# A change to a kernel

A Trainium2 kernel in Tile. Each change is traced through the code before it is run; then its result is given, and at the end why.

## The inputs

From the reference program:

~~~python
D_MODEL = 1024
BATCH = 1
SEQ = 2048
DEPTH = 1
DEC_BATCH = 8
DEC_SEQ = 4
PAST_LEN = 8192
PAGE_SIZE = 128
D_SSM = 512
SSM_GROUP = 16
N_GROUPS = D_SSM // SSM_GROUP
STATE_DIM = 64
N_HEADS = 8
N_KV = 2
HEAD_DIM = 64
Q_GROUP = N_HEADS // N_KV
D_ATTN = N_HEADS * HEAD_DIM
KV_DIM = N_KV * HEAD_DIM
WINDOW = 128
BLOCK = WINDOW
D_FF = 2816
CONV_W = 3
LN_EPS = 1e-5
ALPHA = (2 * DEPTH) ** 0.25
BETA = (8 * DEPTH) ** -0.25
D_IN = D_SSM + D_ATTN + 2 * KV_DIM + 2 * D_MODEL
SPLITS = [D_SSM, D_SSM + D_ATTN, D_SSM + D_ATTN + KV_DIM, D_SSM + D_ATTN + 2 * KV_DIM, D_SSM + D_ATTN + 2 * KV_DIM + D_MODEL]
kernel_name = 'hybrid_s5_swa_sink_convglu_deepnorm_step'
~~~

The reference program's inputs, by name, type and shape:

~~~text
x_prompt: float32 [1, 2048, 1024]
x_sample: float32 [8, 4, 1024]
cache_k_win: float32 [1, 8, 128, 2, 64]
cache_v_win: float32 [1, 8, 128, 2, 64]
state_ssm_re: float32 [1, 8, 32, 64]
state_ssm_im: float32 [1, 8, 32, 64]
state_ffn_conv: float32 [1, 8, 2, 2816]
w_in: float32 [1, 1024, 3328]
ssm_lam_re: float32 [1, 32, 64]
ssm_lam_im: float32 [1, 32, 64]
ssm_log_dt: float32 [1, 32]
ssm_b_re: float32 [1, 32, 64, 16]
ssm_b_im: float32 [1, 32, 64, 16]
ssm_c_re: float32 [1, 32, 16, 64]
ssm_c_im: float32 [1, 32, 16, 64]
ssm_d: float32 [1, 512]
w_glu: float32 [1, 512, 2048]
attn_sinks: float32 [1, 8]
w_attn_br: float32 [1, 512, 1024]
w_o: float32 [1, 1024, 1024]
ln1_g: float32 [1, 1024]
ln1_b: float32 [1, 1024]
w_up: float32 [1, 1024, 5632]
conv_w: float32 [1, 3, 2816]
conv_b: float32 [1, 2816]
w_down: float32 [1, 2816, 1024]
ln2_g: float32 [1, 1024]
ln2_b: float32 [1, 1024]
~~~

## The kernel

This version passes the check below. Parts that the changes do not touch are left out, as marked.

~~~python
import math
from contextlib import ExitStack
import concourse.bass as bass
import concourse.tile as tile
from concourse import mybir
from concourse._compat import with_exitstack
F32 = mybir.dt.float32
F32R = mybir.dt.float32r
I32 = mybir.dt.int32
AF = mybir.ActivationFunctionType
OP = mybir.AluOpType
PSUM = bass.MemoryType.PSUM
DRAM = bass.MemoryType.DRAM
DM, SEQ, TB = 1024, 2048, 512
NBLK = SEQ // TB
SPB = 1
DFF, NF = 2816, 22
NS = 32
WIN = 128
NEG = -1.0e30
ALPHA = 2.0 ** 0.25
SLOTS = 61
FU = 2
GROUPS = ((0, 12), (12, 22))
# ... lines 25 to 35 stand in the diff
GELU_A = 0.044715
GELU_S = math.sqrt(2.0 / math.pi)
def fills(fn):
    fn.fills = True
    return fn
class Background:
    def __init__(self):
        self.now = 0
        self.todo = []
        self.n = 0
    def add(self, at, fn, order=0):
        self.todo.append((self.now + at, -order, self.n, getattr(fn, "fills", False), fn))
        self.n += 1
    def chain(self, at, stages, gap=1):
        for i, fn in enumerate(stages):
            for f in fn if isinstance(fn, tuple) else (fn,):
                if f is not None:
                    self.add(at + i * gap, f, i)
    def tick(self):
        due = sorted((x for x in self.todo if x[0] <= self.now), key=lambda x: (x[3], x[0], x[1], x[2]))
        self.todo = [x for x in self.todo if x[0] > self.now]
        self.now += 1
        for x in due:
            x[4]()
    def drain(self):
        while self.todo:
            self.tick()
@with_exitstack
def tile_hybrid_layer(ctx: ExitStack, tc: tile.TileContext,
                      x_prompt, x_sample, cache_k, cache_v, st_re, st_im, st_conv,
                      w_in, lam_re, lam_im, log_dt, b_re, b_im, c_re, c_im, d_skip,
                      w_glu, sinks, w_br, w_o, ln1_g, ln1_b, w_up, conv_w, conv_b, w_down, ln2_g, ln2_b,
                      y_p, y_s, kwin_p, vwin_p, kwin_s, vwin_s, re_p, im_p, re_s, im_s, conv_p, conv_s):
    nc = tc.nc
    V, A, G, T, SP = nc.vector, nc.scalar, nc.gpsimd, nc.tensor, nc.sync
    const = ctx.enter_context(tc.tile_pool(name="const", bufs=1))
    pool = ctx.enter_context(tc.tile_pool(name="act", bufs=1))
    wp = ctx.enter_context(tc.tile_pool(name="wts", bufs=1))
    small = ctx.enter_context(tc.tile_pool(name="small", bufs=1))
    psum = ctx.enter_context(tc.tile_pool(name="psum", bufs=1, space=PSUM))
    dram = ctx.enter_context(tc.tile_pool(name="dram", bufs=1, space=DRAM))
    ctx.enter_context(tc.manual_schedule())
    cnt = [0]
    def uid(s):
        cnt[0] += 1
        return f"{s}_{cnt[0]}"
    def S(name, cols=512, dt=F32):
        return pool.tile([128, cols], dt, name=uid(name), tag="s", bufs=SLOTS)
    def P(name="ps", shape=(128, 512)):
        return psum.tile(list(shape), F32, name=uid(name), tag="p", bufs=8)
    def sm(name, cols, bufs=8):
        return small.tile([128, cols], F32, name=uid(name), tag=f"sm{cols}", bufs=bufs)
    def act(out, in_, func=AF.Identity, scale=1.0, bias=0.0, **kw):
        if func is AF.Identity and not isinstance(bias, bass.AP) and bias == 0.0 and not isinstance(scale, bass.AP):
            A.activation(out, in_, AF.Copy, scale=scale, **kw)
        else:
            A.activation(out, in_, func, scale=scale, bias=bias, **kw)
    def stt(out, a, s, b, op0, op1, eng=V, **kw):
        eng.scalar_tensor_tensor(out, a, s, b, op0=op0, op1=op1, **kw)
    def tt(out, a, b, op, eng=V):
        eng.tensor_tensor(out, a, b, op=op)
    def ts(out, a, s1, s2=None, op0=OP.mult, op1=None, eng=V):
        if op1 is None:
            eng.tensor_scalar(out, a, s1, None, op0=op0)
        else:
            eng.tensor_scalar(out, a, s1, s2, op0=op0, op1=op1)
    def u_cols(w, r0, kk, c0, m):
        return lambda t: [(t.rearrange("p (k m) -> p k m", k=kk),
                           w[r0:r0 + 128 * kk, c0:c0 + m].rearrange("(k p) m -> p k m", p=128))]
    def unit_src(key):
        k = key[0]
        if k == "u":
            return u_cols(w_in, key[1] * 256, 2, 0, 512)
        if k == "k":
            return u_cols(w_in, 0, 8, 1024, 128)
        if k == "v":
            return u_cols(w_in, 0, 8, 1152, 128)
        if k == "q":
            return lambda t: [(t.rearrange("p (k h m) -> p k h m", k=8, h=2)[:, :, h, :],
                               w_in[:, 512 + h * 256 + key[1] * 64:512 + h * 256 + key[1] * 64 + 64]
                               .rearrange("(k p) m -> p k m", p=128)) for h in range(2)]
        if k == "gs":
            return u_cols(w_in, 0, 8, 1280 + key[1] * 128, 128)
        if k == "ga":
            return u_cols(w_in, 0, 8, 2304 + key[1] * 128, 128)
        if k == "glu":
            return lambda t: [(t.rearrange("p (k h m) -> p k h m", k=4, h=2)[:, :, h, :],
                               w_glu[:, h * DM + key[1] * 128:h * DM + key[1] * 128 + 128]
                               .rearrange("(k p) m -> p k m", p=128)) for h in range(2)]
        if k == "br":
            return lambda t: [(t[64 * h:64 * h + 64].rearrange("p (k m) -> p k m", k=4),
                               w_br[256 * h:256 * h + 256, key[1] * 256:key[1] * 256 + 256]
                               .rearrange("(k p) m -> p k m", p=64)) for h in range(2)]
        if k == "wo":
            return u_cols(w_o, key[2] * 256, 2, key[1] * 512, 512)
        if k == "ua":
            return u_cols(w_up, 0, 8, key[1] * 128, 128)
        if k == "ug":
            return u_cols(w_up, 0, 8, DFF + key[1] * 128, 128)
        if k == "dn":
            return u_cols(w_down, (GROUPS[key[1]][0] + 2 * key[3]) * 128, 2, key[2] * 512, 512)
        raise KeyError(key)
    order = []
    for b in range(NBLK):
        order += [("u", i) for i in range(4)] + [("k",), ("v",)]
# ... lines 141 to 149 stand in the diff
                order += [("ua", f), ("ug", f)]
            order += [("dn", g, h, i) for h in range(2) for i in range((f1 - f0) // 2)]
    class Weights:
        def __init__(self):
            self.raw, self.ready = {}, {}
            self.pos = self.dmas = self.splits = 0
        def load_to(self, n):
            while self.dmas < min(n, len(order)):
                t = wp.tile([128, 1024], F32, name=uid("wr"), tag="wr", bufs=3)
                for d, s in unit_src(order[self.dmas])(t):
                    SP.dma_start(d, s)
                self.raw[self.dmas] = t
                self.dmas += 1
        def split_to(self, n, eng=None):
            while self.splits < min(n, len(order)):
                t = self.raw.pop(self.splits)
                hi = wp.tile([128, 1024], F32R, name=uid("wh"), tag="wh", bufs=4)
                lo = wp.tile([128, 1024], F32R, name=uid("wl"), tag="wl", bufs=4)
                act(hi, t)
                e = eng or (G if self.splits % 3 == 2 and self.splits > 24 else V)
                tt(lo, t, hi.bitcast(F32), OP.subtract, eng=e)
                self.ready[self.splits] = (hi, lo)
                self.splits += 1
        def ahead(self):
            self.load_to(self.pos + 4)
            self.split_to(self.pos + 3)
        def order_key(self):
            return order[self.pos - 1] if self.pos else None
        def get(self, key, held=0):
            assert order[self.pos] == key, (order[self.pos], key)
            i = self.pos
            self.pos += 1
            self.load_to(i + 4)
            self.split_to(i + min(3, 4 - held))
            return self.ready.pop(i)
    W = Weights()
    bg = Background()
    def ws_unit(hi, lo, kk, xh, xl, cols, psl=None, late=False, part=(0, None)):
        psl = psl or [P() for _ in cols]
        ops = [(k, w, x) for k in range(kk) for w, x in ((hi, xh), (hi, xl), (lo, xh))]
        if late:
            ops = ([(k, hi, xh) for k in range(kk)] + [(k, lo, xh) for k in range(kk)]
                   + [(k, hi, xl) for k in range(kk)])
        for i, (k, w, x) in list(enumerate(ops))[part[0]:part[1]]:
            for ps, (c0, n) in zip(psl, cols):
                T.matmul(ps[:, :n], w[:, k, :], x[k][:, c0:c0 + n], start=(i == 0), stop=(i == len(ops) - 1))
        return psl
    def tok_mm(ps, ah, al, wh, wl, first, last, m):
        T.matmul(ps[:m], ah, wh, start=first, stop=False)
        T.matmul(ps[:m], ah, wl, start=False, stop=False)
        T.matmul(ps[:m], al, wh, start=False, stop=last)
    def sample_mm(ps, a, wh, wl, first, last):
# ... lines 202 to 206 left out
    def wide(n):
        t = [S("sp", 512, F32R) for _ in range((n + 7) // 8)]
# ... lines 209 to 247 left out
        ps = P()
# ... lines 249 to 256 left out
    for ct in range(4):
        for n in TABS:
            tabs[n, ct] = dram.tile([128, 512], F32, name=f"tab_{n}_{ct}")
# ... lines 260 to 266 left out
    def ssm_tables():
# ... lines 268 to 275 left out
        for r, src in enumerate((b_re, b_im)):
            SP.dma_start(bl4[:, r], src.rearrange("(a g) p c -> (g p) a c", g=2))
        cl = S("cl")
        for r, src in enumerate((c_re, c_im)):
# ... lines 280 to 432 left out
        def tile_steps(ct):
            A0, A1 = 4 * ct, 4 * ct + 4
# ... lines 435 to 438 left out
            def repeated(m, r, n):
                v = m[r][:, ct * 128:(ct + 1) * 128].rearrange("p (a c) -> p a c", c=16)
# ... lines 441 to 448 left out
            def into():
# ... lines 450 to 452 left out
                D.br = [S("brep"), S("brep")]
                for r in range(2):
                    act(xwv[r][:, :, 3, :], repeated(bm, r, 1)[:, :, 0, :])
                    act(D.br[r].rearrange("p (a s c) -> p a s c", s=4, c=16), repeated(bm, r, 4))
                cmul1(xwv[0][:, :, 0:3, :], xwv[1][:, :, 0:3, :], bm, pw3, 3,
                      D.s[:, 0:384].rearrange("p (a s c) -> p a s c", s=3, c=16))
            def out():
# ... lines 460 to 462 left out
                for r, nm in enumerate(("cr", "ci")):
                    made[nm, ct] = D.cw[r]
                    bg.add(2, lambda d=tabs[nm, ct], t=D.cw[r]: SP.dma_start(d, t))
            @fills
            def products():
                for r, nm in enumerate(("xr", "xi")):
# ... lines 469 to 473 left out
                    made[nm, ct] = o
                    bg.add(2, lambda d=tabs[nm, ct], t=o: SP.dma_start(d, t))
                D.ps = P()
                psv = D.ps.rearrange("p (a g t c) -> p a g t c", a=4, g=2, t=4)
                c0 = [c_[:, ct * 128:(ct + 1) * 128] for c_ in (cm[0], cneg)]
                for a in range(4):
                    for r in range(2):
                        T.matmul(psv[:, a, :, 0, :], D.br[r][:, a * 128:(a + 1) * 128], c0[r][:, a * 32:(a + 1) * 32],
                                 start=(r == 0), stop=(r == 1))
                    for r in range(2):
                        T.matmul(psv[:, a, :, 1:4, :], D.br[r][:, a * 128:(a + 1) * 128],
                                 D.cw[r].rearrange("p (a g t c) -> p a g t c", a=4, g=2, t=4)[:, a, :, 0:3, :],
                                 start=(r == 0), stop=(r == 1))
            def same():
# ... lines 488 to 497 left out
                made["tp", ct] = tp
                bg.add(2, lambda: SP.dma_start(tabs["tp", ct], tp))
                D.__dict__.clear()
            def phases():
# ... lines 502 to 514 left out
                made["er", ct], made["ei", ct] = er, ei
                bg.add(3, lambda: SP.dma_start(tabs["er", ct], er))
                bg.add(3, lambda: SP.dma_start(tabs["ei", ct], ei))
            return [into, out, products, same], phases
        steps = [(1, c_transposed)]
        gen = parameters()
        for i in range(5):
            steps.append((2 + i, lambda: next(gen, None)))
        steps.append((6, first_phases))
        for ct in range(4):
            fs, ph = tile_steps(ct)
            steps += [(CT0[ct] + i, f) for i, f in zip(TS, fs)]
            steps.append((CT0[ct] + TP, ph))
        return steps
# ... lines 529 to 531 left out
    def x_load(B, halves=(0, 1)):
# ... lines 533 to 538 left out
        if B.sp:
# ... lines 540 to 554 left out
        ps = P()
        for i in range(n):
            T.matmul(ps[:, 0:128], ident, mask[:, 0, :], start=True, stop=True)
    def x_split(B, k):
        if B.sp and k == 0:
            B.xs = wide(8)
        ps = P()
# ... lines 562 to 564 left out
        hi, lo = S("xh", 544, F32R), S("xl", 544, F32R)
        act(hi[:, 0:512], ps)
        tt(lo[:, 0:512], ps, hi[:, 0:512].bitcast(F32), OP.subtract)
        if B.sp:
            p2 = P()
            transpose_to(p2[:, 0:32], B.xin[4, h][0:32, c * 128:(c + 1) * 128], 32)
            act(hi[:, 512:544], p2[:, 0:32])
            act(B.xs[k][:, 0:32], p2[:, 0:32])
            tt(lo[:, 512:544], p2[:, 0:32], hi[:, 512:544].bitcast(F32), OP.subtract)
            tt(B.xs[k][:, 32:64], p2[:, 0:32], hi[:, 512:544].bitcast(F32), OP.subtract)
        B.xh[k], B.xl[k] = hi, lo
    def split(B, src, scale=None, name="z", own=None):
        n = 512 if own is not None else B.n
        hi, lo = S(name + "h", 544, F32R), S(name + "l", 544, F32R)
        if scale is None:
            act(hi[:, 0:n], src[:, 0:n])
            tt(lo[:, 0:n], src[:, 0:n], hi[:, 0:n].bitcast(F32), OP.subtract)
        else:
            act(hi[:, 0:n], src[:, 0:n], scale=scale)
            stt(lo[:, 0:n], src[:, 0:n], scale, hi[:, 0:n].bitcast(F32), OP.mult, OP.subtract)
# ... lines 585 to 588 left out
        return hi, lo
    def ssm_chain(B, ct):
        C = Blk()
        C.t = {}
        def load(names):
            for n in names:
                if B.b == 0:
                    C.t[n] = made.pop((n, ct))
                else:
                    C.t[n] = S("tb" + n)
                    SP.dma_start(C.t[n], tabs[n, ct])
        def load_in():
            load(("xr", "xi", "er", "ei"))
        def load_out():
            load(("cr", "ci", "tp"))
        @fills
        def s0():
            ps = P()
            for a in range(4):
                g = 8 * ct + 2 * a
                transpose_to(ps[:, a * 128:(a + 1) * 128], uT[:, g:g + 2].rearrange("p g s c -> p (g s c)"), 128)
            C.u = S("uP", 544)
            C.w = 136 if B.sp else 128
            C.uv = C.u[:, 0:4 * C.w].rearrange("p (a k) -> p a k", a=4)
            act(C.uv[:, :, 0:128], ps.rearrange("p (a k) -> p a k", a=4))
            if B.sp:
                ps = P()
                for a in range(4):
                    transpose_to(ps[:, a * 8:(a + 1) * 8], B.usT[ct][0:8, a * 128:(a + 1) * 128], 8)
                act(C.uv[:, :, 128:136], ps[:, 0:32].rearrange("p (a k) -> p a k", a=4))
        na = 1 if B.sp else 2
        @fills
        def s1():
            C.x = []
            for h in range(4 // na):
                ps = P()
                xv = ps[:, 0:2 * na * C.w].rearrange("p (a r k) -> p a r k", a=na, r=2)
                for a in range(na):
                    for r, n in enumerate(("xr", "xi")):
# ... lines 628 to 633 left out
        def s2():
            C.m = []
            if B.sp:
                C.xs = sm("xs", 64, 4)
                xs = C.xs.rearrange("p (r a k) -> p a r k", r=2, a=4)
            for h in range(2):
# ... lines 640 to 642 left out
                for i in range(0, 2, na):
# ... lines 644 to 646 left out
                    if B.sp:
# ... lines 648 to 651 left out
        def s3():
            for h in range(2):
                t1, t2, v1, v2 = C.m[h]
                for a in range(2):
                    gp = 4 * ct + 2 * h + a
# ... lines 657 to 659 left out
        def s4():
            C.h = []
            for h in range(2):
# ... lines 663 to 665 left out
                gp = 4 * ct + 2 * h
# ... lines 667 to 675 left out
        def s5():
# ... lines 677 to 684 left out
            C.y = ps
            if B.sp:
                ps = P()
                ops = ((lambda a: C.uv[:, a, 128:136], "tp"), (lambda a: B.h0[:, 0, 4 * ct + a, :], "cr"),
                       (lambda a: B.h0[:, 1, 4 * ct + a, :], "ci"))
                for i, (lhs, n) in enumerate(ops):
                    for a in range(4):
                        T.matmul(ps[32 * a:32 * a + 8, 0:128], lhs(a), C.t[n][:, a * 128:(a + 1) * 128],
                                 start=(i == 0), stop=(i == 2))
                C.ysp = ps
        def s6():
            C.yk = S("yk")
            act(C.yk.rearrange("p (t g c) -> p g t c", t=4, c=16), C.y.rearrange("p (g t c) -> p g t c", t=4, c=16))
            if B.sp:
                C.yks = S("yks")
                for a in range(4):
                    act(C.yks[0:8].rearrange("p (t a g c) -> p a g t c", t=4, a=4, g=2)[:, a],
                        C.ysp[32 * a:32 * a + 8, 0:128].rearrange("p (g t c) -> p g t c", t=4, c=16))
                sl = slice(4 * ct, 4 * ct + 4)
                h0, hn = B.h0, B.hn
                f = lambda r: a4[:, r, sl][:, :, None].to_broadcast([128, 4, 8])
                t1 = sm("hs", 32, 2)[:, :].rearrange("p (a b) -> p a b", a=4)
                for r in range(2):
                    xs = C.xs[:, r * 32:(r + 1) * 32].rearrange("p (a b) -> p a b", a=4)
                    tt(t1, h0[:, r, sl, :], f(0), OP.mult)
                    tt(hn[:, r, sl, :], t1, xs, OP.add)
                    tt(t1, h0[:, 1 - r, sl, :], f(1), OP.mult)
                    tt(hn[:, r, sl, :], hn[:, r, sl, :], t1, OP.add if r else OP.subtract)
        @fills
        def s7():
            ps = P()
            for t in range(4):
                transpose_to(ps[:, t * 128:(t + 1) * 128], C.yk[:, t * 128:(t + 1) * 128], 128)
            C.yt = ps
            if B.sp:
                ps = P()
                for t in range(4):
                    transpose_to(ps[:, t * 8:(t + 1) * 8], C.yks[0:8, t * 128:(t + 1) * 128], 8)
                C.yts = ps
        def s8():
            n = B.n
            y = S("y", 544)
            act(y[:, 0:512].rearrange("p (k t) -> p t k", t=4), C.yt.rearrange("p (t k) -> p t k", t=4))
            if B.sp:
                act(y[:, 512:544], C.yts[:, 0:32])
            q = S("yq", 544)
            act(q[:, 0:n], y[:, 0:n], AF.Square)
            stt(q[:, 0:n], q[:, 0:n], 1.0 / GELU_A, y[:, 0:n], OP.add, OP.mult)
            C.yy, C.q = y, q
        def s9():
            n, y, q = B.n, C.yy, C.q
            act(q[:, 0:n], q[:, 0:n], AF.Tanh, scale=GELU_S * GELU_A)
# ... lines 737 to 743 stand in the diff
        mk = mask[:, 2:4] if first else mask[:, 0:2]
        mk = mk.rearrange("p a k -> p (a k)")
        @fills
        def a0():
            C.s = [P(), P()]
            for j in range(4):
                o = C.s[j // 2][:, (j % 2) * 256:(j % 2) * 256 + 256]
                q = B.q[j][kv][:, qb * 128:(qb + 1) * 128]
                ks = slice(qb * 128, qb * 128 + 256)
                T.matmul(o, q, kh[kv][:, ks], start=True, stop=False)
                T.matmul(o, q, kl[kv][:, ks], start=False, stop=True)
        def a1():
            C.p = [S("pp"), S("pp")]
            C.nm = sm("nm", 4)
            for j in range(4):
                h = 4 * kv + j
                V.tensor_tensor_reduce(out=C.p[j // 2][:, (j % 2) * 256:(j % 2) * 256 + 256],
                                       in0=C.s[j // 2][:, (j % 2) * 256:(j % 2) * 256 + 256], in1=mk,
                                       scale=-0.125, scalar=nsk[:, h:h + 1], op0=OP.add, op1=OP.min,
                                       accum_out=C.nm[:, j:j + 1])
            C.es = sm("es", 4)
            tt(C.es, C.nm, sk[:, 4 * kv:4 * kv + 4], OP.add)
        def a2():
            C.sum = sm("su", 4)
            for j in range(4):
                o = C.p[j // 2][:, (j % 2) * 256:(j % 2) * 256 + 256]
                act(o, o, AF.Exp, scale=-1.0, bias=C.nm[:, j:j + 1], accum_out=C.sum[:, j:j + 1])
            act(C.es, C.es, AF.Exp)
            tt(C.sum, C.sum, C.es, OP.add)
            V.reciprocal(C.sum, C.sum)
        def a3():
            for j in range(4):
                o = C.p[j // 2][:, (j % 2) * 256:(j % 2) * 256 + 256]
                ts(o, o, C.sum[:, j:j + 1], eng=G)
        @fills
        def a4_():
            C.t = [P(), P()]
            for kt in range(2):
                for j in range(4):
                    o = (j % 2) * 256 + kt * 128
                    transpose_to(C.t[kt][:, j * 128:(j + 1) * 128], C.p[j // 2][:, o:o + 128], 128)
            B.pt[qb, kv] = [S("pt"), S("pt")]
            for kt in range(2):
                act(B.pt[qb, kv][kt], C.t[kt])
            C.__dict__.clear()
        @fills
        def a6():
            if kv == 1:
                B.ops[qb] = P()
                for h in range(2):
                    r = slice(64 * h, 64 * h + 64)
                    pt = B.pt.pop((qb, h))
# ... lines 796 to 809 left out
    def sample_consts(B):
        B.h0 = small.tile([128, 2, 16, 8], F32, name="h0", tag="h0", bufs=1)
        B.hn = small.tile([128, 2, 16, 8], F32, name="hn", tag="hn", bufs=1)
        hl_, sl = S("h0l"), S("sl")
        for r, src in enumerate((st_re, st_im)):
# ... lines 815 to 819 left out
        for i, (r0, n) in enumerate(parts):
# ... lines 821 to 831 left out
        B.ms = small.tile([128, 192], F32, name="msm", tag="msm", bufs=1)
# ... lines 833 to 837 left out
        B.srow = small.tile([128, 2, 2], F32, name="srow", tag="srow", bufs=1)
        B.qs = small.tile([128, 8, 4, 4], F32, name="qs", tag="qs", bufs=1)
        B.kvs = small.tile([128, 2, 32], F32, name="kvs", tag="kvs", bufs=1)
# ... lines 841 to 844 left out
        ps = P()
# ... lines 846 to 853 left out
        ps = P()
        for i, (r0, n) in enumerate(parts):
            transpose_to(ps[:, r0:r0 + n], cl[0:n, i * 128:(i + 1) * 128], n)
        act(csi.rearrange("p b j f -> p (b j f)"), ps[:, 0:352])
    def sample_chain(B):
# ... lines 859 to 872 left out
        def c1():
# ... lines 874 to 887 left out
            for i, dst in enumerate((kwin_s, vwin_s)):
# ... lines 889 to 892 left out
        def c2():
            st = [P(), P()]
            for b in range(8):
                for kv in range(2):
                    r = slice(64 * kv, 64 * kv + 64)
                    T.matmul(st[kv][:, b * 16:b * 16 + 16], C.kt[b // 4][r, (b % 4) * 128:(b % 4) * 128 + 128],
                             B.qs[r, b].rearrange("p j t -> p (j t)"), start=True, stop=True)
            for kv in range(2):
                r = slice(64 * kv, 64 * kv + 64)
                T.matmul(st[kv][0:32, 128:256], B.kvs[r, 0, :], B.qs[r].rearrange("p b j t -> p (b j t)"),
                         start=True, stop=True)
            C.a, C.b = S("sa"), S("sb")
            for kv in range(2):
                act(C.a[:, kv * 128:(kv + 1) * 128], st[kv][:, 0:128])
                act(C.b[0:32, kv * 128:(kv + 1) * 128], st[kv][0:32, 128:256])
        @fills
        def c4():
# ... lines 910 to 913 left out
            C.p = S("sp")
# ... lines 915 to 940 left out
        def c8():
# ... lines 942 to 957 left out
            for j in range(4):
                if j not in B.oh:
                    B.oh[j], B.ol[j] = S("oh", 544, F32R), S("ol", 544, F32R)
                hi = B.oh[j][:, 512:544].rearrange("p (t b) -> p t b", t=4)
                lo = B.ol[j][:, 512:544].rearrange("p (t b) -> p t b", t=4)
                act(hi, ov[:, j])
                tt(lo, ov[:, j], hi.bitcast(F32), OP.subtract)
            B.ready += 1
            C.__dict__.clear()
        return [c0, None, c1, c2, c4, c6, c8]
    def sample_state_out(B):
        for r, dst in enumerate((re_s, im_s)):
# ... lines 970 to 975 left out
    def ln_part(B, i, h):
        m = rows(B, i)
        if h == 0:
            B.st[i] = small.tile([128, 2, 6], F32, name=uid("st"), tag="st", bufs=6)
        V.bn_stats(B.st[i][:m, h, :], B.z[i][h][:m, 0:512])
    def ln_stats(B, i):
        m = rows(B, i)
        st = B.st.pop(i)
        mv = sm("mv", 2)
        rs = sm("rs", 2)
        V.bn_aggr(mv[:m], st[:m])
# ... lines 987 to 1024 left out
    def ln2_last(B, i):
        st, mv, rs, z = B.st.pop(i), sm("mv", 2), sm("rs", 2), B.z.pop(i)
        V.bn_aggr(mv, st)
# ... lines 1028 to 1034 left out
    def new_block(b):
        B = Blk()
        B.b, B.t0, B.sp, B.last = b, b * TB, b == SPB, b == NBLK - 1
        B.n = 544 if B.sp else 512
        B.ready = 0
        B.cols = [(0, 256), (256, 288)] if B.sp else [(0, 512)]
        B.nt = 5 if B.sp else 4
        B.xh, B.xl, B.gyh, B.gyl, B.oh, B.ol, B.ops, B.pt = {}, {}, {}, {}, {}, {}, {}, {}
        B.q, B.st, B.xin, B.xk = {}, {}, {}, {}
        return B
    def body(B, nxt):
        n, cols = B.n, B.cols
        segs = [(i, c0, min(c, 512 - c0)) for i, (c0, c) in enumerate(cols)]
        ups = [P() for _ in range(B.nt)]
        for i in range(4):
            hi, lo = (w.rearrange("p (k m) -> p k m", k=2) for w in W.get(("u", i), 0 if B.b else max(0, 3 - i)))
            for kk in range(2):
# ... lines 1052 to 1055 left out
                for s in range(4):
                    tok_mm(ups[s], B.xh[k][:, s:512:4], B.xl[k][:, s:512:4], hi[:, kk], lo[:, kk],
                           k == 0, k == 7, 128)
                if B.sp:
                    sample_mm(ups[4], B.xs[k], hi[:, kk], lo[:, kk], k == 0, k == 7)
            if i == 3:
                for s in range(4):
                    (act if s % 2 else V.tensor_copy)(uT[:, :, s, :], ups[s].rearrange("p (g c) -> p g c", c=16))
                if B.sp:
# ... lines 1065 to 1068 left out
                    B.usT = [S("usT") for ct in range(4)]
                    def spread():
                        for ct in range(4):
                            for s in range(4):
                                SP.dma_start(B.usT[ct][0:8].rearrange("p (g s c) -> p g s c", s=4, c=16)[:, :, s, :],
                                            us[8 * s:8 * s + 8, ct * 128:(ct + 1) * 128]
# ... lines 1075 to 1078 left out
        def full(key, kk=8):
            hi, lo = (w.rearrange("p (k m) -> p k m", k=kk) for w in W.get(key))
            ps = ws_unit(hi, lo, kk, B.xh, B.xl, cols)
# ... lines 1082 to 1086 left out
            V.tensor_copy(vt[:, 0, :], vt[:, 4, :])
        ps = full(("k",))
        for i, c0, c in segs:
            sl = slice(128 + c0, 128 + c0 + c)
            for h in range(2):
                for r in range(2):
                    act(kh[h][64 * r:64 * r + 64, sl], ps[i][64 * h:64 * h + 64, 0:c])
            for h in range(2):
                r = slice(64 * h, 64 * h + 64)
                for o in (r, slice(64 - 64 * h, 128 - 64 * h)):
                    tt(kl[h][o, sl], ps[i][r, 0:c], kh[h][r, sl].bitcast(F32), OP.subtract)
        if B.last:
            kx = S("kx")
            act(kx[:, 0:128], ps[0][:, 384:512])
        if B.sp:
            act(B.kvs[:, 0, :], ps[1][:, 256:288])
        bg.tick()
        ps = full(("v",))
        vr = S("vr", 544)
        for i, c0, c in segs:
            act(vr[:, c0:c0 + c], ps[i][:, 0:c])
        if B.sp:
            act(B.kvs[:, 1, :], ps[1][:, 256:288])
        @fills
        def value_rows():
            ps = P()
            for i in range(4):
                transpose_to(ps[:, i * 128:(i + 1) * 128], vr[:, i * 128:(i + 1) * 128], 128)
            act(vt[:, 1:5, :].rearrange("p a d -> p (a d)"), ps)
        bg.add(1, value_rows)
        bg.tick()
        def query(j):
            ps = full(("q", j))
            B.q[j] = [S("q", 512, F32R) for _ in range(2)]
            for i, c0, c in segs:
                for h in range(2):
                    r, o = (slice(64 * x, 64 * x + 64) for x in (h, 1 - h))
                    act(B.q[j][h][r, c0:c0 + c], ps[i][r, 0:c])
                for h in range(2):
                    r, o = (slice(64 * x, 64 * x + 64) for x in (h, 1 - h))
                    tt(B.q[j][h][o, c0:c0 + c], ps[i][r, 0:c], B.q[j][h][r, c0:c0 + c].bitcast(F32), OP.subtract)
            if B.sp:
                act(B.qs[:, :, j, :], ps[1][:, 256:288].rearrange("p (t b) -> p b t", t=4))
            bg.tick()
        if B.b:
            for j in range(4):
                query(j)
        if B.last:
            t = S("kwo")
            ps = P()
            transpose_to(ps[:, 0:128], kx[:, 0:128], 128)
            act(t[:, 0:128], ps[:, 0:128])
            G.dma_start(kwin_p.rearrange("w h d -> w (h d)"), t[:, 0:128])
            G.dma_start(vwin_p.rearrange("w h d -> w (h d)"), vt[:, 4, :])
        def attention(at):
# ... lines 1142 to 1148 stand in the diff
        for j in range(8):
            if B.b == 0 and j == QP:
                for i in range(4):
                    query(i)
                attention(TA)
            ps = full(("gs", j))
            t = S("gs", 544)
            for p_, (c0, c) in zip(ps, cols):
                act(t[:, c0:c0 + c], p_[:, 0:c], AF.Tanh, scale=0.5)
            gs.append(t)
            bg.tick()
        ta = {}
        def gate_a(j):
            ps = full(("ga", j))
            t = S("ta", 544)
            for p_, (c0, c) in zip(ps, cols):
# ... lines 1165 to 1181 stand in the diff
                act(t[:, c0:c0 + c], b_[:, 0:c], AF.Tanh, scale=0.5)
                stt(t[:, c0:c0 + c], t[:, c0:c0 + c], 1.0, a_[:, 0:c], OP.add, OP.mult)
            stt(gs[j][:, 0:n], gs[j][:, 0:n], 1.0, t[:, 0:n], OP.add, OP.mult)
            bg.tick()
        B.gyh.clear()
        B.gyl.clear()
        if B.sp:
            sample_state_out(B)
        B.z = {}
# ... lines 1191 to 1199 stand in the diff
                j = 2 * jj + h
                ps = ws_unit(hi[:, :, h], lo[:, :, h], 4, B.oh, B.ol, cols)
                if h:
                    W.ahead()
                t = ta.pop(j)
                for p_, (c0, c) in zip(ps, cols):
                    stt(t[:, c0:c0 + c], t[:, c0:c0 + c], 1.0, p_[:, 0:c], OP.add, OP.mult)
                stt(t[:, 0:n], gs[j][:, 0:n], 0.5, t[:, 0:n], OP.mult, OP.add)
                mh[j], ml[j] = split(B, t, 0.5, "mg", ms[j])
                gs[j] = None
            bg.tick()
            if jj == 2:
                for i in range(B.nt):
                    z = [S("xr"), S("xr")]
                    for h in range(2):
                        sl = slice(h * 512, (h + 1) * 512)
                        if i < 4:
                            SP.dma_start(z[h], x_prompt[B.t0 + i * 128:B.t0 + (i + 1) * 128, sl])
                        else:
                            for t in range(4):
                                SP.dma_start(z[h][8 * t:8 * t + 8], x_sample[:, t, sl])
                    B.z[i] = z
        B.xh.clear()
        B.xl.clear()
        B.oh.clear()
        B.ol.clear()
        B.q.clear()
        bg.drain()
        def wo_mm(ps, i, hi, lo, k0):
            m = rows(B, i)
            c0 = i * 128
            for kk in range(2):
                k = k0 + kk
                if i == 4:
                    sample_mm(ps, ms[k], hi[:, kk], lo[:, kk], k == 0, k == 7)
                else:
                    tok_mm(ps, mh[k][:, c0:c0 + m], ml[k][:, c0:c0 + m], hi[:, kk], lo[:, kk], k == 0, k == 7, m)
        def lower_rows(z, ps, m):
            if m == 32:
                tt(z[:32, 0:512], z[:32, 0:512], ps[32:64], OP.add)
        def wo_evict(ps, i, h):
            m = rows(B, i)
            z = B.z[i][h]
            stt(z[:m, 0:512], z[:m, 0:512], ALPHA, ps[:m], OP.mult, OP.add)
            lower_rows(z, ps, m)
            ln_part(B, i, h)
        g1t, b1t = bcast(ln1_g, "g1t"), bcast(ln1_b, "b1t")
        acc = [P() for _ in range(B.nt)]
        for i in range(4):
            hi, lo = (w.rearrange("p (k m) -> p k m", k=2) for w in W.get(("wo", 0, i)))
            for t in range(B.nt):
                wo_mm(acc[t], t, hi, lo, 2 * i)
            bg.tick()
        W.load_to(W.pos + 4)
        W.split_to(W.pos + 3)
        for t in range(B.nt):
            if t == 4:
                W.split_to(W.pos + 4)
            wo_evict(acc[t], t, 0)
        acc = {}
        four = [[w.rearrange("p (k m) -> p k m", k=2) for w in W.get(("wo", 1, i), i)] for i in range(4)]
        x1h = {k: S("x1h", 544, F32R) for k in range(8)}
        x1l = {k: S("x1l", 544, F32R) for k in range(8)}
        tps = {}
        scales = {}
        def ln_scale(i):
            scales[i] = ln_stats(B, i)
        def ln1(i):
            m = rows(B, i)
            rs = scales.pop(i)
            z = B.z[i]
            act(z[1][:m, 0:512], z[1][:m, 0:512], AF.Identity, scale=rs[:m, 0:1], bias=rs[:m, 1:2])
            ts(z[0][:m, 0:512], z[0][:m, 0:512], rs[:m, 0:1], rs[:m, 1:2], op0=OP.mult, op1=OP.add)
        def x1_transpose(i):
            m = rows(B, i)
            for k in range(8):
                src = B.z[i][k // 4][:m, (k % 4) * 128:(k % 4) * 128 + 128]
                if i == 4:
                    if k == 0:
# ... lines 1279 to 1291 left out
        def x1_evict(half):
# ... lines 1293 to 1298 left out
            f = [S("x1f") for _ in range(4)]
# ... lines 1300 to 1324 left out
        for t in ([0, 4, 1] if B.sp else [0, 1]):
# ... lines 1326 to 1331 left out
        if B.sp:
# ... lines 1333 to 1350 left out
        if B.sp:
            for fn in x1_evict(2):
                fn()
# ... lines 1354 to 1358 left out
        def ffn_tail(f, pa, meanwhile):
            ae = S("ae", 544)
            G.tensor_copy(ae[:, 0:2], cc[:, :, f])
            for i, c0, c in segs:
                act(ae[:, 2 + c0:2 + c0 + c], pa[i][:, 0:c])
# ... lines 1364 to 1369 left out
            if B.sp:
# ... lines 1371 to 1373 left out
                act(ex[:, 16:48], pa[1][:, 256:288])
# ... lines 1375 to 1386 left out
        def ffn_gate(f, pg, meanwhile):
            c_ = fst.c
            for p_, (c0, c) in zip(pg, cols):
# ... lines 1390 to 1393 left out
        def first_units():
            units = [(n_, f) for f in range(2) for n_ in ("ua", "ug")]
            w = [[x.rearrange("p (k m) -> p k m", k=8) for x in W.get(key, i)] for i, key in enumerate(units)]
            if B.sp:
                halves = cols
# ... lines 1399 to 1405 left out
            def half0(i, late=False, part=(0, None)):
                if not B.sp and v0[i] is None:
                    pv_[i] = [P()]
                    v0[i], v1[i] = pv_[i][0][:, 0:256], pv_[i][0][:, 256:512]
                ws_unit(*w[i], 8, x1h, x1l, halves[0:1], v0[i:i + 1], late=late, part=part)
            def half1(i, late=False):
                if B.sp:
                    v1[i] = P()
                    pv_[i] = [v0[i], v1[i]]
                ws_unit(*w[i], 8, x1h, x1l, halves[1:2], v1[i:i + 1], late=late)
# ... lines 1416 to 1422 left out
            for i in (2, 3):
                if i == FU:
                    x1_transpose(2)
                    x1_transpose(3)
                    for fn in x1_evict(1):
                        fn()
# ... lines 1429 to 1436 left out
        for g, (f0, f1) in enumerate(GROUPS):
            if B.sp:
                hs.update(zip(range(f0, f1), wide(f1 - f0)))
            if g == 1 and nxt is not None and nxt.sp:
                steps = sample_consts(nxt)
                for at in (1, 6, 9):
                    bg.add(at, lambda: next(steps, None))
            if g == 0:
                first_units()
            for f in range(f0 or 2, f1):
                wa = [w.rearrange("p (k m) -> p k m", k=8) for w in W.get(("ua", f))]
                pa = ws_unit(*wa, 8, x1h, x1l, cols)
                ffn_tail(f, pa, W.ahead)
                bg.tick()
                wg = [w.rearrange("p (k m) -> p k m", k=8) for w in W.get(("ug", f))]
                pg = ws_unit(*wg, 8, x1h, x1l, cols)
                hh[f], hl[f] = ffn_gate(f, pg, W.ahead)
                bg.tick()
            if g == 1:
                x1h.clear()
                x1l.clear()
# ... lines 1458 to 1499 left out
                if outer:
                    four = [get(nu - 4 + i, i) for i in range(4)]
                    for t in range(B.nt):
                        for i in range(4):
                            dn_mm(t, nu - 4 + i, four[i])
                        dn_evict(t)
                        ln2_last(B, t)
                    del four
            hh.clear()
            hl.clear()
            hs.clear()
        if nxt is not None:
            nxt.tb = bg.now
        if not B.last:
            for t in range(B.nt):
                n0, n1, n2 = ln2_chain(B, t)
                bg.add(0, n0)
                bg.add(t, n1)
                bg.add(t + 1, n2)
    def last_states():
        ps = P()
        for r in range(2):
            transpose_to(ps[0:16, r * 128:(r + 1) * 128], hc[:, r, :], 128)
        t = S("hco")
        act(t[0:16, 0:256], ps[0:16, 0:256])
        for r, dst in enumerate((re_p, im_p)):
            G.dma_start(dst.rearrange("(a g) p -> a (g p)", g=2), t[0:16, r * 128:(r + 1) * 128])
        ps = P()
        transpose_to(ps[0:44, 0:128], cc.rearrange("p j f -> p (j f)"), 128)
        t = S("cco")
        act(t[0:44, 0:128], ps[0:44, 0:128])
        G.dma_start(conv_p.rearrange("j (f p) -> (j f) p", p=128), t[0:44, 0:128])
        co = conv_s.rearrange("b j (f p) -> (b j f) p", p=128)
        cs2 = cso.rearrange("p b j f -> p (b j f)")
        for r0, m in ((0, 128), (128, 128), (256, 96)):
            ps = P()
            transpose_to(ps[0:m, 0:128], cs2[:, r0:r0 + m], 128)
            t = S("cso")
            act(t[0:m, 0:128], ps[0:m, 0:128])
            G.dma_start(co[r0:r0 + m], t[0:m, 0:128])
    B = new_block(0)
    x_quarter(B, 0)
    W.load_to(1)
    x_quarter(B, 1)
    W.load_to(2)
    x_load(B, (1,))
    W.load_to(3)
    vector_loads()
    x_split(B, 0)
    x_split(B, 1)
    warm_up(10)
    for at, step in ssm_tables():
        bg.add(at, step)
# ... lines 1553 to 1564 stand in the diff
    bg.drain()
_INS = ['x_prompt', 'x_sample', 'cache_k_win', 'cache_v_win', 'state_ssm_re', 'state_ssm_im', 'state_ffn_conv',
        'w_in', 'ssm_lam_re', 'ssm_lam_im', 'ssm_log_dt', 'ssm_b_re', 'ssm_b_im', 'ssm_c_re', 'ssm_c_im', 'ssm_d',
        'w_glu', 'attn_sinks', 'w_attn_br', 'w_o', 'ln1_g', 'ln1_b', 'w_up', 'conv_w', 'conv_b', 'w_down',
        'ln2_g', 'ln2_b']
_OUTS = [(1, 2048, 1024), (8, 4, 1024), (1, 1, 128, 2, 64), (1, 1, 128, 2, 64), (1, 8, 128, 2, 64),
         (1, 8, 128, 2, 64), (1, 1, 32, 64), (1, 1, 32, 64), (1, 8, 32, 64), (1, 8, 32, 64),
         (1, 1, 2, 2816), (1, 8, 2, 2816)]
def build(nc):
    aps = {}
    shapes = {'x_prompt': (1, 2048, 1024), 'x_sample': (8, 4, 1024), 'cache_k_win': (1, 8, 128, 2, 64),
              'cache_v_win': (1, 8, 128, 2, 64), 'state_ssm_re': (1, 8, 32, 64), 'state_ssm_im': (1, 8, 32, 64),
              'state_ffn_conv': (1, 8, 2, 2816), 'w_in': (1, 1024, 3328), 'ssm_lam_re': (1, 32, 64),
              'ssm_lam_im': (1, 32, 64), 'ssm_log_dt': (1, 32), 'ssm_b_re': (1, 32, 64, 16),
              'ssm_b_im': (1, 32, 64, 16), 'ssm_c_re': (1, 32, 16, 64), 'ssm_c_im': (1, 32, 16, 64),
              'ssm_d': (1, 512), 'w_glu': (1, 512, 2048), 'attn_sinks': (1, 8), 'w_attn_br': (1, 512, 1024),
              'w_o': (1, 1024, 1024), 'ln1_g': (1, 1024), 'ln1_b': (1, 1024), 'w_up': (1, 1024, 5632),
              'conv_w': (1, 3, 2816), 'conv_b': (1, 2816), 'w_down': (1, 2816, 1024), 'ln2_g': (1, 1024),
              'ln2_b': (1, 1024)}
    args = []
    for name in _INS:
        ap = nc.dram_tensor(f"in_{name}", shapes[name], F32, kind="ExternalInput").ap()
        args.append(ap if name == 'x_sample' else ap[0])
    for i, shape in enumerate(_OUTS):
        ap = nc.dram_tensor(f"out_{i}", shape, F32, kind="ExternalOutput").ap()
        for _ in range({0: 1, 1: 0, 2: 2, 3: 2, 6: 2, 7: 2, 10: 2}.get(i, 1)):
            ap = ap[0]
        args.append(ap)
    with tile.TileContext(nc) as tc:
        tile_hybrid_layer(tc, *args)
def kernel(**inputs):
    import numpy as np
    import concourse.bacc as bacc
    from concourse.bass_utils import run_bass_kernel_spmd
    nc = bacc.Bacc("TRN2", target_bir_lowering=False, num_devices=1)
    build(nc)
    arrays = {f"in_{name}": np.ascontiguousarray(inputs[name]) for name in _INS}
    r = run_bass_kernel_spmd(nc, [arrays], core_ids=[0])
    return tuple(r.results[0][f"out_{i}"] for i in range(len(_OUTS)))
~~~

## The check

Each version is built for the chip and then run in the instruction-level simulator with its race detector on. The run must end, and the outputs must be finite and agree with the reference within bounds. A version can fail by a data race, a semaphore race, a deadlock, NaN or inf, wrong values, a read of memory that it has not written, or a refusal by the build. The simulator fills memory that was never written with NaN and refuses most reads of bytes that still belong to an earlier tile. Tile gives a tile its slot at its first write; tiles of one tag take their slots in the order in which the code first writes them, while other ready work may be reordered; a deadlock over slots is found when the kernel is built.

## Change 1, to the kernel above

~~~diff
--- before.py
+++ after.py
@@ -25,11 +25,9 @@
 CT0 = (7, 9, 10, 11)
 TS, TP, TC = (0, 1, 3, 4), 3, 4
 TA = 1
-ST = (2, 3, 5, 6)
-ST1 = (2, 3, 5, 6)
+ST = (2, 5, 7, 10)
 AT = 1
-AT1 = 1
-AS = 7
+AS = 9
 AS0 = 5
 SC = 9
 QP = 8
@@ -141,9 +139,7 @@
         gq = [("gs", j) for j in range(8)]
         at = 0 if b else QP
         order += gq[:at] + [("q", j) for j in range(4)] + gq[at:]
-        order += [("ga", j) for j in range(8) if b == 0] + [("glu", j) for j in range(8)]
-        for jj in range(4):
-            order += [("ga", j) for j in (2 * jj, 2 * jj + 1) if b] + [("br", jj)]
+        order += [("ga", j) for j in range(8)] + [("glu", j) for j in range(8)] + [("br", jj) for jj in range(4)]
         order += [("wo", h, i) for h in range(2) for i in range(4)]
         for g, (f0, f1) in enumerate(GROUPS):
             for f in range(f0, f1):
@@ -737,7 +733,9 @@
             stt(y[:, 0:n], q[:, 0:n], 1.0, y[:, 0:n], OP.add, OP.mult)
             B.gyh[ct], B.gyl[ct] = split(B, y, 0.5, "gy")
             C.__dict__.clear()
-        return [load_in, None, s0, s1, s2, (load_out, s3), s4, s5, s6, s7, s8, s9]
+        if B.b == 0:
+            return [load_in, load_out], [s0, s1, s2, s3, s4, None, s5, s6, s7, s8, s9]
+        return [], [load_in, None, s0, None, s1, s2, (load_out, s3), s4, None, s5, s6, s7, s8, s9]
     def attn_chain(B, qb, kv):
         C = Blk()
         first = B.b == 0 and qb == 0
@@ -1142,7 +1140,7 @@
             for i in range(8):
                 bg.chain(at + ((AS if B.b else AS0) * i) // 5, attn_chain(B, i // 2, i % 2))
         if B.b:
-            attention(AT1 if B.sp else AT)
+            attention(AT)
         if B.sp:
             bg.chain(SC, sample_chain(B))
         gs = []
@@ -1165,17 +1163,18 @@
                 act(t[:, c0:c0 + c], p_[:, 0:c], AF.Tanh, scale=0.5)
             ta[j] = t
             bg.tick()
-        if B.b == 0:
-            if QP == 8:
-                for i in range(4):
-                    query(i)
-                attention(TA)
-            for j in range(8):
-                gate_a(j)
+        if B.b == 0 and QP == 8:
+            for i in range(4):
+                query(i)
+            attention(TA)
+        for j in range(8):
+            gate_a(j)
         for j in range(8):
             hi, lo = (w.rearrange("p (k h m) -> p k h m", k=4, h=2) for w in W.get(("glu", j)))
-            pa = ws_unit(hi[:, :, 0], lo[:, :, 0], 4, B.gyh, B.gyl, cols)
-            pb = ws_unit(hi[:, :, 1], lo[:, :, 1], 4, B.gyh, B.gyl, cols)
+            pa, pb = ([P() for _ in cols] for _ in range(2))
+            for part in ((0, 9), (9, 12)) if j == 0 else ((0, 12),):
+                for h, ps in enumerate((pa, pb)):
+                    ws_unit(hi[:, :, h], lo[:, :, h], 4, B.gyh, B.gyl, cols, ps, part=part)
             W.ahead()
             t = S("tb", 544)
             for a_, b_, (c0, c) in zip(pa, pb, cols):
@@ -1191,9 +1190,6 @@
         mh, ml = {}, {}
         ms = wide(8) if B.sp else [None] * 8
         for jj in range(4):
-            for j in (2 * jj, 2 * jj + 1):
-                if j not in ta:
-                    gate_a(j)
             assert B.ready == B.nt
             hi, lo = (w.rearrange("p (k h m) -> p k h m", k=4, h=2) for w in W.get(("br", jj)))
             for h in range(2):
@@ -1553,12 +1549,11 @@
     for b in range(NBLK):
         nxt = new_block(b + 1) if b + 1 < NBLK else None
         for ct in range(4):
-            st = ssm_chain(B, ct)
-            if b:
-                bg.chain((ST1 if B.sp else ST)[ct], st)
-            else:
-                bg.add(CT0[ct] + TC, st[0])
-                bg.chain(CT0[ct] + TC, st[2:])
+            tables, steps = ssm_chain(B, ct)
+            at = ST[ct] if b else CT0[ct] + TC
+            for fn in tables:
+                bg.add(at, fn)
+            bg.chain(at, steps)
         body(B, nxt)
         if nxt is not None:
             B = nxt
~~~

### Trace

1. Hunks in order.
   - Constants: `ST` becomes (2, 5, 7, 10), `ST1` and `AT1` go, and `AS` becomes 9. This touches stage ticks only.
   - `order`: for blocks after the first, all eight `ga` units now precede `glu`, and `br` follows `glu`.
   - `ssm_chain` returns (tables, steps). Block 0 gets both loads at once and a `None` before `s5`. Later blocks get two `None`s.
   - `attention(AT)` is called for every later block.
   - The `gate_a` loop runs before `glu` in every block.
   - In `glu`, `pa` and `pb` are allocated together, and unit 0 is issued as parts (0, 9) and (9, 12).
   - `gate_a` is dropped from the `br` loop.
   - The caller adds the table loads and chains the steps.

2. Weight order. `get` asserts `order[self.pos] == key`. A later block consumes u, k, v, q0..3, gs0..7, ga0..7, glu0..7, br0..3, wo. The new list has exactly that sequence. For block 0, `at = QP = 8` puts the queries after all eight gs units, where the code runs them, then ga, glu and br. The counts are unchanged, so the assert holds, and the `held` arguments do not move.

3. Names. `ST1` was used in the caller and `AT1` in the attention call, and both uses are gone. `AT = 1`, `TA` and `AS0` remain. `ssm_chain` returns a pair on both paths and the caller unpacks a pair. `ws_unit` has signature `psl=None, late=False, part=(0, None)`, so `cols, ps, part=part` binds correctly.

4. Split of `glu` unit 0. With `kk=4` there are 12 ops, three per k. Part (0, 9) covers k = 0..2 and part (9, 12) covers k = 3. `enumerate(ops)` precedes the slice, so `start=(i == 0)` is true only at op 0 and `stop` only at op 11. Does opening `pb` between the two parts of `pa` clear the bits of `pa`? The Trainium skill's PSUM page says a first matmul clears a whole bank on its quadrants. Each `P()` is a 128 by 512 fp32 tile, which is one full bank, so `pa` and `pb` lie in different banks. Closed. With `B.sp`, `cols` has two entries of at most 288 columns, so four banks are used, as many as `pa` and `pb` held together before.

5. Block 0 table loads. `load_out` pops cr, ci and tp from `made` at `CT0[ct] + TC` = CT0 + 4. `same` writes `made["tp", ct]` at CT0 + TS[3] = CT0 + 4, the same tick. Which runs first? The sort key is (fills, time, -order, n). The printed line above `def same()` is a matmul argument, so `same` carries no `@fills`. `load_out` carries none either. Times are equal and both orders are 0 from `bg.add`. `ssm_tables` steps were added before the block loop, so `same` has the smaller n and runs first. xr and xi come from `products` at +3, er and ei from `phases` at +3, and cr and ci from `out` at +1. No KeyError arises. In later blocks the loads remain inside the chain: `load_in` at 0 before `s1` at 4, and `load_out` sorted before `s3`, both of order 6, by n.

6. Is `gyh[3]` ready before `glu` 0? Let u be the number of ticks in the u loop, whose lines are partly left out. In the passing code `s9` for ct 3 was at 6 + 11 = 17, so 18 ticks were needed out of u + 2 + 4 + 8 = u + 14. Hence u is at least 4 in later blocks. New: 10 + 13 = 23, needing 24 ticks out of u + 22, at least 26. Closed with room. Block 0: `s9` at 15 + 10 = 25 needs 26 ticks; u + 2 + 8 + 4 + 8 gives 26 with u = 4. It fits exactly, provided block 0 ticks as the later blocks do. The old figure there only needed u = 3, and the deciding line is not printed.

7. `assert B.ready == B.nt` at `br` 0. Old starts ended at (7·7)//5 = 9, new at (9·7)//5 = 12, three ticks later. Ticks between attention and `br` 0: old 8 gs + 8 glu + 2 ga = 18, new 8 + 8 + 8 = 24. The margin grows. Block 0 still uses `AS0`. The sample chain starts at SC = 9 with unchanged stages.

8. Slots of tag "s", 61 in all. For block 1 near tick 22, printed holders are xh/xl 16, gs 8, ta about 5 or 6, q 8, gy 6 to 8, oh/ol 8. That is around 54 plus attention and sample temporaries, whose lines are partly hidden. Old holders near tick 20 were 48 plus more closely packed attention chains. The total cannot be formed. Against the growth, the attention and ssm chains are spread out, and after ga 7 the 16 xh/xl slots have no further reader, where formerly they lived into `br`. So `br`, with 10 "xr" and 16 "mg" tiles, becomes lighter.

9. PSUM slots in block 1. With u = 4, `s1` of ct 2 (7 + 4 = 11), `s5` of ct 0 (2 + 9 = 11) and `a0` of the first chain (11) coincide if that chain starts with `a0`. They would hold 4 + 2 + 2 = 8 banks while the next gs unit needs two. Tick 14 repeats it. Does that close a cycle? The blocked party is the gs matmul and its Tanh on ScalarE. `a1` frees two banks by `V.tensor_tensor_reduce`, and its inputs are finished scores. Nothing printed on VectorE before it waits on the gs result, so it drains. The printed lines therefore show a stall; the body of `s2` and the chain's return list are left out.

10. Data ordering. `load_in` and `load_out` for later blocks read DRAM tables that block 0 wrote, and both are tile accesses that Tile orders. `ta` is written in `gate_a` and popped in `br`, with all eight present beforehand. `a_` and `b_` in the `glu` eviction follow the second part in program order, and Tile waits on its matmul. Nothing crosses unsynchronised.

11. Weighing. No certain fault was met. The riskiest new access is `load_out` popping `tp` in the tick that creates it, closed by n in the sort key; next come slot pressure and the exact fit of block 0, neither shown to break by a printed line. The forecast is a pass, with a deadlock over slots as the main remaining risk.

Verdict before the run: it passes the check (chance of passing: 66 in 100).

### Result

The version deadlocked.

~~~text
DeadlockException: Deadlock detected!
Tile ps_1165_7181 (needed by I-7183, InstMatmult from kernel.py::191) is waiting for a slot of tag 'p' of pool 'psum' (bufs=8); all of that tag's slots are held by ps_1157_7133, ps_1158_7146, ps_1159_7159, ps_1160_7162, ps_1161_7165, ps_1162_7168, ps_1163_7171, ps_1164_7172.
If the tiles on a line above must be live at the same time, raise bufs= for their tag or give some of them another tag.
  line 1595, in kernel: build(nc)
  line 1588, in build: with tile.TileContext(nc) as tc:
~~~

## Trying a fix

Step 9 named this meeting. ps_1157 and ps_1158 fit `s5`, ps_1159 to ps_1162 `s1`, ps_1163 and ps_1164 `a0`; ps_1165 is the next unit's. `ST` set it off. Moving block 1's attention one tick later parts them and keeps `ST`.

~~~diff
--- before.py
+++ after.py
@@ -28,4 +28,5 @@
 ST = (2, 5, 7, 10)
 AT = 1
+AT1 = 2
 AS = 9
 AS0 = 5
@@ -1141,5 +1142,5 @@
                 bg.chain(at + ((AS if B.b else AS0) * i) // 5, attn_chain(B, i // 2, i % 2))
         if B.b:
-            attention(AT)
+            attention(AT1 if B.sp else AT)
         if B.sp:
             bg.chain(SC, sample_chain(B))
~~~

With four ticks in the u loop, `a0` moves to ticks 12, 13, 15, 17, 19, 21, 22 and 24, clear of 11 and 14. There `s5` and `s1` hold six banks and the unit takes two: exactly eight. Attention still ends earlier relative to `br` than before the change. The remaining risk is the 61 slots of tag `s` in block 1, which the first deadlock may have hidden; the left-out stages prevent a full count. Chance of passing: 70 in 100.

The patched version passed the check.

The run confirms that the meeting was the fault and that one tick suffices; it was not made on a chip. Four u ticks was a reading of left-out lines, never printed. `ST` did not set it off alone: the two added `None`s count as well. With either one left out, `s1`, `s5` and `a0` do not meet in one tick for u = 4. The patch cures the fault. It gives up one tick of block 1's early attention start, and at ticks 11 and 14 no bank is spare. Blocks 2 and 3 need no such shift: with `na = 2` the same stages hold five banks.

## Why change 1 failed

The rule, stated with the check: tiles of one tag are first written in code order.

The tries give the meeting of stages, but not why full PSUM cannot drain. The releasers run in the next tick, so they are written after the unit that lacks a bank. `a1` first-writes `C.p = [S("pp"), S("pp")]` and `s6` first-writes `C.yk = S("yk")`. Both are tag "s", as is the unit's own `t = S("gs", 544)`, whose first write is the Tanh of the missing matmul. So the matmul waits for a bank, the bank for `a1` or `s6`, and these for the Tanh. `s2`, which releases the four banks of `s1`, comes later too; the tiles it appends to `C.m` are in lines left out. That it is held in the same way is inferred from the message, which still lists those four banks as held.

Before the change, `ST1 = (2, 3, 5, 6)` put `s1` at 5, 6, 8 and 9, while attention began at 11 for u = 4, so `s5` plus `s1` made at most six.

On a chip. The build stops while the instructions are being ordered, so no program exists and nothing reaches a chip.

The trace in hindsight. Step 9 found the right stages and the full count, then closed with "Nothing printed on VectorE before it waits on the gs result, so it drains". It looked at the engine queue and at the inputs of `a1`, and assumed that its output was free to be written. The check's own wording on first writes within a tag spoke against that, for `a1` and for `s6` alike. The patched version leaves that order as it is and keeps the banks from filling before the unit.

Step 8 named no second fault, and the patched version passed with `SLOTS` at 61.

To carry over. When a change moves background stages to other ticks, add up the PSUM tiles all stages leave open at the end of each tick; if the next unit finds fewer free than it needs, check whether the instructions that release them must first-write a tile of a tag that the unit's own eviction has yet to write.
